# Two-layer trunk: gated convolution and three attention branches, then convolutional gated FFN

A Trainium2 kernel in Tile, and a series of changes to it. Each change is traced through the code, then its result is given.

Each layer projects normalised activations with weights and activations split into F32R high and low parts, so a product is three matmuls accumulated in one PSUM tile. PSUM is shared by two tags, `mm` and `aux`, of four one-bank tiles each. The end of the RMS normalisation, the convolution with its layer normalisation and the attentions are Python generators in `self.side`; `tick()` advances each by one step between main-stream matmuls, which fixes the order in which their instructions are traced. RMS normalisation is deferred: a sum of squares in `sqacc` becomes `rstd` for the token-major evacuations, and `RB`, a broadcast of it, scales the channel-major results. Tile adds the waits between engines, and a tile's slot passes on when all accesses to its previous owner are done.

## The inputs

The reference program's inputs, by name, type and shape:

~~~text
x: float32 [1, 512, 1024]
g_mix: float32 [2, 1024]
w_in: float32 [2, 1024, 6656]
gate_b: float32 [2, 4, 1024]
a_conv_w: float32 [2, 31, 256]
a_conv_b: float32 [2, 256]
a_ln_g: float32 [2, 256]
a_ln_b: float32 [2, 256]
na_qn: float32 [2, 64]
na_kn: float32 [2, 64]
na_rpb: float32 [2, 4, 15, 31]
dil_qn: float32 [2, 64]
dil_kn: float32 [2, 64]
swa_qn: float32 [2, 64]
swa_kn: float32 [2, 64]
swa_sink: float32 [2, 4]
w_branch: float32 [2, 4, 256, 1024]
w_out: float32 [2, 1024, 1024]
g_ffn: float32 [2, 1024]
w_up: float32 [2, 1024, 5632]
ffn_conv_w: float32 [2, 3, 5632]
ffn_conv_b: float32 [2, 5632]
w_down: float32 [2, 2816, 1024]
~~~

## The kernel

This version passes the check below.

~~~python
from contextlib import ExitStack
from itertools import chain
import numpy as np
import concourse.bass as bass
from concourse import mybir
F32 = mybir.dt.float32
F32R = mybir.dt.float32r
I32 = mybir.dt.int32
AF = mybir.ActivationFunctionType
ALU = mybir.AluOpType
AX = mybir.AxisListType
PSUM = bass.MemoryType.PSUM
P = 128
L = 2
D = 1024
S = 512
KT = D // P
NB = S // P
DFF = 2816
NF = DFF // P
EPS = 1e-6
BIG = 1e30
EB = 4
LAG = 3
_PAR = {}
_npar = 0
for _n, _w in (('g_mix', 8), ('g_ffn', 8), ('gate_b', 32), ('a_conv_w', 62), ('a_conv_b', 2), ('ln_g', 2),
               ('ln_b', 2), ('ffn_conv_w', 132), ('ffn_conv_b', 44), ('qkg', 6), ('ropeg', 64), ('sink', 4)):
    _PAR[_n] = _npar
    _npar += _w
NPAR = _npar
C_ID, C_ONE, C_DIL, C_SWA, C_COS, C_SIN = 0, 128, 136, 1032, 1416, 1480
NCST = 1544
WARM = 9
PHASE = 24
ORDER = (1, 2, 3, 0)
COL_A, COL_NA, COL_DIL, COL_SWA = 4096, 4608, 5376, 6144
def weight_units():
    units = []
    tok = lambda *cols: units.extend(('in_t', (cols, k, 2), 1024) for k in range(0, 8, 2))
    tok((COL_NA, 512))
    tok((COL_NA + 512, 256), (COL_DIL + 512, 256))
    tok((COL_DIL, 512))
    for j in (2, 0, 3, 1):
        units.append(('in_d', COL_A + j * P, 1024))
    tok((COL_SWA, 512))
    for n in ORDER:
        for d in range(8):
            units.append(('in_d', n * D + d * P, 1024))
            if d in (2, 6):
                units.append(('branch', (n, d // 4), 1024))
    for d in range(8):
        units.append(('out', d, 1024))
    for i in range(NF):
        units.append(('up', i * P, 1024))
        units.append(('up', DFF + i * P, 1024))
    for m in range(8):
        for k0, kn in ((0, 8), (8, 7), (15, 7)):
            units.append(('down', (m, k0, kn), kn * P))
    return units
UNITS = weight_units()
WLEN = sum(u[2] for u in UNITS) * P
def pack_weights(w_in, w_branch, w_out, w_up, w_down):
    out = np.empty((L, WLEN), np.float32)
    for l in range(L):
        off = 0
        for kind, a, n in UNITS:
            dst = out[l, off:off + n * P]
            off += n * P
            if kind == 'in_t':
                cols, k0, kn = a
                src = np.concatenate([w_in[l][k0 * P:(k0 + kn) * P, c:c + w] for c, w in cols], 1)
                src = src.reshape(kn, P, 512).transpose(1, 0, 2)
            elif kind == 'branch':
                b, h = a
                src = w_branch[l][b].reshape(2, P, 8, P)[:, :, 4 * h:4 * h + 4].transpose(1, 2, 0, 3)
            elif kind == 'down':
                m, k0, kn = a
                src = w_down[l][k0 * P:(k0 + kn) * P, m * P:(m + 1) * P].reshape(kn, P, P).transpose(1, 0, 2)
            else:
                w, c = {'in_d': (w_in, a), 'up': (w_up, a), 'out': (w_out, 0 if kind != 'out' else a * P)}[kind]
                src = w[l][:, c:c + P].reshape(8, P, P).transpose(1, 0, 2)
            dst.reshape(src.shape)[...] = src
    return out
def pack_params(i):
    out = np.empty((L, P, NPAR), np.float32)
    def put(l, name, arr):
        out[l, :, _PAR[name]:_PAR[name] + arr.shape[1]] = arr
    for l in range(L):
        put(l, 'g_mix', i['g_mix'][l].reshape(8, P).T)
        put(l, 'g_ffn', i['g_ffn'][l].reshape(8, P).T)
        put(l, 'gate_b', i['gate_b'][l].reshape(32, P).T)
        put(l, 'a_conv_w', i['a_conv_w'][l].reshape(31, 2, P).transpose(2, 1, 0).reshape(P, 62))
        put(l, 'a_conv_b', i['a_conv_b'][l].reshape(2, P).T)
        put(l, 'ln_g', i['a_ln_g'][l].reshape(2, P).T)
        put(l, 'ln_b', i['a_ln_b'][l].reshape(2, P).T)
        put(l, 'ffn_conv_w', i['ffn_conv_w'][l].reshape(3, 44, P).transpose(2, 1, 0).reshape(P, 132))
        put(l, 'ffn_conv_b', i['ffn_conv_b'][l].reshape(44, P).T)
        cols, rope = [], []
        for name in ('na_qn', 'na_kn', 'dil_qn', 'dil_kn', 'swa_qn', 'swa_kn'):
            g = i[name][l]
            if not name.startswith('na'):
                rope.append(g[:16])
                g = np.concatenate([np.ones(16, np.float32), g[16:]])
            cols.append(np.concatenate([g, g]))
        put(l, 'qkg', np.stack(cols, 1))
        put(l, 'ropeg', np.broadcast_to(np.concatenate(rope), (P, 64)))
        put(l, 'sink', np.broadcast_to(i['swa_sink'][l], (P, 4)))
    return out
def na_tables(rpb):
    c_of = np.arange(S) // 8
    r_of = np.arange(S) % 8
    parts = []
    pad = np.concatenate([rpb.reshape(L, 4, -1), np.full((L, 4, 1), -BIG, np.float32)], -1)
    for blk, k0, k1 in ((1, 0, 384), (0, 0, 256), (3, 256, 512)):
        q = blk * P + np.arange(P)
        k = np.arange(k0, k1)
        cq, rq, ck, rk = c_of[q][:, None], r_of[q][:, None], c_of[k][None], r_of[k][None]
        cs = np.clip(cq - 8, 0, 48)
        ok = (ck >= cs) & (ck < cs + 16)
        idx = np.where(ok, (rk - rq + 7) * 31 + np.where(ok, ck - cq + 15, 0), 15 * 31)
        parts.append(pad[:, :, idx])
    return np.ascontiguousarray(np.concatenate(parts, -1), np.float32)
def constants():
    c = np.zeros((P, NCST), np.float32)
    c[:, C_ID:C_ID + P] = np.eye(P)
    c[:, C_ONE:C_ONE + 8] = 1.0
    p = np.arange(P)[:, None]
    d = np.arange(896)[None] - p - 384
    cnt = (np.abs(d) <= 64).astype(int) + ((d % 4 == 0) & (np.abs(d) <= 256)) + (d % 16 == 0)
    c[:, C_DIL:C_DIL + 896] = np.where(cnt > 0, np.log(np.maximum(cnt, 1)), -BIG)
    d = np.arange(384)[None] - P - p
    c[:, C_SWA:C_SWA + 384] = np.where(np.abs(d) <= 128, 0.0, -BIG)
    inv = np.power(500000.0, -(np.arange(0, 16, 2) / 16.0)).astype(np.float32)
    ang = (np.arange(S, dtype=np.float32)[:, None] * inv[None]).astype(np.float32).astype(np.float64)
    cos, sin = np.cos(ang), np.sin(ang)
    c[:, C_COS:C_COS + 64] = np.concatenate([cos, cos], 1).reshape(NB, P, 16).transpose(1, 0, 2).reshape(P, 64)
    c[:, C_SIN:C_SIN + 64] = np.concatenate([sin, -sin], 1).reshape(NB, P, 16).transpose(1, 0, 2).reshape(P, 64)
    return c
class Trunk:
    LOOK = 2
    def __init__(self, nc, tc, xT, W, PAR, TB, CST, out):
        self.nc, self.tc = nc, tc
        self.xT, self.W, self.PAR, self.TB, self.CST, self.out = xT, W, PAR, TB, CST, out
    def weights(self, upto, ahead=3000, parts=1, queue=None):
        nc = self.nc
        while self.w_emitted < min(upto, len(self.w_list)):
            l, off, n = self.w_list[self.w_emitted]
            with self.tc.high_priority(offset=ahead):
                raw = self.wpool.tile([P, 1024], F32, name="w_raw", tag="w_raw", bufs=2)
                hi = self.wpool.tile([P, 1024], F32R, name="w_hi", tag="w_hi", bufs=3)
                lo = self.wpool.tile([P, 1024], F32R, name="w_lo", tag="w_lo", bufs=3)
                src = self.W[l, off:off + n * P].rearrange("(p c) -> p c", p=P)
                for i in range(parts):
                    s = slice(i * n // parts, (i + 1) * n // parts)
                    (queue or nc.sync).dma_start(raw[:, s], src[:, s])
                for i in range(parts):
                    s = slice(i * n // parts, (i + 1) * n // parts)
                    nc.scalar.activation(hi[:, s], raw[:, s], AF.Copy)
                    nc.vector.tensor_tensor(lo[:, s], raw[:, s], hi[:, s].bitcast(F32), ALU.subtract)
            self.w_ready.append((hi, lo))
            self.w_emitted += 1
    def unit(self):
        self.weights(self.w_used + self.LOOK)
        self.w_used += 1
        return self.w_ready.pop(0)
    def mm(self):
        return self.psum.tile([P, 512], F32, name="mm", tag="mm", bufs=4)
    def aux(self):
        return self.psum.tile([P, 512], F32, name="aux", tag="aux", bufs=4)
    def prod(self, ps, wh, wl, xh, xl, start, stop):
        mm = self.nc.tensor.matmul
        mm(ps, lhsT=wh, rhs=xh, start=start, stop=False)
        mm(ps, lhsT=wh, rhs=xl, start=False, stop=False)
        self.last_mm = mm(ps, lhsT=wl, rhs=xh, start=False, stop=stop)
    def after_mm(self, ins):
        info = mybir.DependencyInfo(mybir.DependencyClass.NoSync, mybir.DependencyReason.SCHED_ONLY)
        self.tc.add_manual_dep(ins.ins, self.last_mm.ins.name, info, reason="pace")
    def block(self, ps):
        hi, lo = self.unit()
        for k in range(KT):
            s = slice(k * P, (k + 1) * P)
            self.prod(ps, hi[:, s], lo[:, s], self.Xh[k], self.Xl[k], k == 0, k == KT - 1)
            if k == KT // 2 - 1:
                self.tick()
    def rsqrt(self, pool, x, shape, y):
        v = self.nc.vector
        ii = pool.tile(shape, I32, name="rs_i", tag="rs_i", bufs=2)
        q = pool.tile(shape, F32, name="rs_q", tag="rs_q", bufs=2)
        v.tensor_single_scalar(ii, x.bitcast(I32), 1, ALU.logical_shift_right)
        v.tensor_scalar(y.bitcast(I32), ii, -1.0, float(0x5f3759df), ALU.mult, ALU.add)
        for _ in range(3):
            v.scalar_tensor_tensor(q, y, -0.5, y, ALU.mult, ALU.mult)
            v.tensor_tensor(q, q, x, ALU.mult)
            v.scalar_tensor_tensor(y, q, 1.5, y, ALU.add, ALU.mult)
    def par(self, name, i, rows=slice(None)):
        c = _PAR[name] + i
        return self.prm[rows, c:c + 1]
    def start_norm(self, g):
        self.norm_g = g
        self.sqacc = self.norm.tile([P, S + PHASE], F32, name="sqacc", tag="RB", bufs=1)[:, :S]
        self.Xh, self.Xl = [], []
    def norm_tile(self, d, xn, pool):
        nc = self.nc
        g = self.par(self.norm_g, d)
        xh = self.xpool.tile([P, S], F32R, name=f"xh{d}", tag=f"xh{d}", bufs=1)
        xl = self.xpool.tile([P, S], F32R, name=f"xl{d}", tag=f"xl{d}", bufs=1)
        nc.scalar.activation(xh, xn, AF.Copy, scale=g)
        nc.vector.scalar_tensor_tensor(xl, xn, g, xh.bitcast(F32), ALU.mult, ALU.subtract)
        self.Xh.append(xh)
        self.Xl.append(xl)
        if d == 0:
            nc.scalar.activation(self.sqacc, xn, AF.Square)
        else:
            sq = pool.tile([P, S], F32, name="sq", tag="sq", bufs=2)
            nc.scalar.activation(sq, xn, AF.Square)
            nc.vector.tensor_tensor(self.sqacc, self.sqacc, sq, ALU.add)
    def finish_norm(self, delay):
        nc = self.nc
        sqacc = self.sqacc
        self.rstd = self.norm.tile([P, NB], F32, name="rstd", tag="rstd", bufs=2)
        rstd = self.rstd
        def work():
            for _ in range(delay):
                yield
            ps = self.mm()
            for b in range(NB):
                nc.tensor.matmul(ps[:, b:b + 1], lhsT=sqacc[:, b * P:(b + 1) * P],
                                 rhs=self.cst[:, C_ONE:C_ONE + 1], start=True, stop=True)
            v = self.norm.tile([P, NB], F32, name="ms", tag="ms", bufs=2)
            nc.vector.tensor_scalar(v, ps[:, 0:NB], 1.0 / D, EPS, ALU.mult, ALU.add)
            self.rsqrt(self.norm, v, [P, NB], rstd)
            dg = self.scratch()
            for b in range(NB):
                nc.vector.tensor_scalar(dg[:, b * P:(b + 1) * P], self.ident, 0.0, rstd[:, b:b + 1], ALU.mult, ALU.add)
            yield
            yield
            ps = self.aux()
            for b in range(NB):
                t = slice(b * P, (b + 1) * P)
                nc.tensor.matmul(ps[:, t], lhsT=dg[:, t], rhs=self.ident, start=True, stop=True)
            self.RB = self.norm.tile([P, S + PHASE], F32, name="RB", tag="RB", bufs=1)[:, :S]
            nc.scalar.activation(self.RB, ps, AF.Copy)
            yield
        self.side.append(work())
    def glu(self):
        nc = self.nc
        for j in range(2):
            u = self.gp.tile([P, 542], F32, name="cv", tag="cv", bufs=4)
            nc.gpsimd.memset(u[:, 0:15], 0.0)
            nc.gpsimd.memset(u[:, 527:542], 0.0)
            ps = self.mm()
            self.block(ps)
            t = self.gp.tile([P, S], F32, name="t1", tag="t1", bufs=2)
            nc.vector.tensor_tensor(t, ps, self.RB, ALU.mult)
            th = self.gp.tile([P, S], F32, name="th", tag="th", bufs=3)
            nc.scalar.activation(th, t, AF.Tanh, scale=0.5)
            self.tick()
            ps = self.mm()
            self.block(ps)
            a = self.gp.tile([P, S], F32, name="t1", tag="t1", bufs=2)
            nc.vector.scalar_tensor_tensor(a, ps, 0.5, self.RB, ALU.mult, ALU.mult)
            nc.vector.scalar_tensor_tensor(u[:, 15:527], th, 1.0, a, ALU.add, ALU.mult)
            self.tick()
            self.glu_u.append(u)
    def conv(self):
        nc = self.nc
        v = nc.vector
        accs = []
        for j in range(2):
            u = self.glu_u[j]
            acc = self.gp.tile([P, 542], F32, name="cv", tag="cv", bufs=4)[:, :S]
            w = lambda t: self.par('a_conv_w', j * 31 + t)
            v.tensor_scalar(acc, u[:, 0:S], w(0), self.par('a_conv_b', j), ALU.mult, ALU.add)
            for t in range(1, 31):
                self.after_mm(v.scalar_tensor_tensor(acc, u[:, t:t + S], w(t), acc, ALU.mult, ALU.add))
                if t % 5 != 2:
                    yield
            accs.append(acc)
        yield
        mv = self.norm.tile([P, NB, 2], F32, name="mv", tag="mv", bufs=1)
        st = self.norm.tile([P, NB, 6], F32, name="bst", tag="bst", bufs=1)
        pss = []
        for h in range(2):
            ps = self.aux()
            for b in range(2):
                for j in range(2):
                    tb = 2 * h + b
                    nc.tensor.transpose(out=ps[:, (b * 2 + j) * P:(b * 2 + j + 1) * P],
                                        in_=accs[j][:, tb * P:(tb + 1) * P], identity=self.ident)
            for b in range(2):
                v.bn_stats(st[:, 2 * h + b, :], ps[:, b * 256:(b + 1) * 256])
                v.bn_aggr(mv[:, 2 * h + b, :], st[:, 2 * h + b, :])
            pss.append(ps)
        ve = self.norm.tile([P, NB], F32, name="ms", tag="ms", bufs=2)
        v.tensor_scalar(ve, mv[:, :, 1], 1.0, EPS, ALU.mult, ALU.add)
        r = self.norm.tile([P, NB], F32, name="rln", tag="rln", bufs=1)
        self.rsqrt(self.norm, ve, [P, NB], r)
        yield
        uns = []
        for h in range(2):
            un = self.gp.tile([P, 542], F32, name="cv", tag="cv", bufs=4)
            for b in range(2):
                tb = 2 * h + b
                v.tensor_scalar(un[:, b * 256:(b + 1) * 256], pss[h][:, b * 256:(b + 1) * 256], mv[:, tb, 0:1],
                                r[:, tb:tb + 1], ALU.subtract, ALU.mult)
            uns.append(un)
        for _ in range(2):
            yield
        yh, yl = self.y_tiles()
        for j in range(2):
            ps = self.aux()
            for tb in range(NB):
                nc.tensor.transpose(out=ps[:, tb * P:(tb + 1) * P],
                                    in_=uns[tb // 2][:, (tb % 2) * 256 + j * P:(tb % 2) * 256 + (j + 1) * P],
                                    identity=self.ident)
            z = self.gp.tile([P, 542], F32, name="cv", tag="cv", bufs=4)
            nc.scalar.activation(z[:, :S], ps, AF.Identity, scale=self.par('ln_g', j), bias=self.par('ln_b', j))
            th = self.gp.tile([P, S], F32, name="th", tag="th", bufs=3)
            nc.scalar.activation(th, z[:, :S], AF.Tanh, scale=0.5)
            v.scalar_tensor_tensor(z[:, :S], th, 1.0, z[:, :S], ALU.add, ALU.mult)
            nc.scalar.activation(yh[:, j, :], z[:, :S], AF.Copy, scale=0.5)
            v.scalar_tensor_tensor(yl[:, j, :], z[:, :S], 0.5, yh[:, j, :].bitcast(F32), ALU.mult, ALU.subtract)
            yield
        self.Y[0] = (yh, yl)
    def y_tiles(self):
        return [self.gp.tile([P, 2, S], F32R, name=n, tag=n, bufs=2) for n in ("yh", "yl")]
    def token_major(self, evac, banks=None):
        pss = [(banks or self.mm)() for _ in range(NB)]
        mm = self.nc.tensor.matmul
        def prods(b, k):
            t, s = slice(b * P, (b + 1) * P), slice((k % 2) * S, (k % 2 + 1) * S)
            mm(pss[b], lhsT=self.Xh[k][:, t], rhs=hi[:, s], start=k == 0, stop=False)
            mm(pss[b], lhsT=self.Xh[k][:, t], rhs=lo[:, s], start=False, stop=False)
            self.last_mm = mm(pss[b], lhsT=self.Xl[k][:, t], rhs=hi[:, s], start=False, stop=k == KT - 1)
        for k in range(KT - 2):
            if k % 2 == 0:
                hi, lo = self.unit()
            for b in range(NB):
                prods(b, k)
            self.tick()
        hi, lo = self.unit()
        for b in range(NB):
            prods(b, KT - 2)
            prods(b, KT - 1)
            if not banks:
                evac(b, pss[b])
            if b % 2 == 1:
                self.tick()
        if banks:
            for b in range(NB):
                evac(b, pss[b])
    def qk_stats(self, Q, nq, nk, rope):
        nc = self.nc
        v = nc.vector
        H = nq + nk
        ss = self.ap.tile([P, NB, 8], F32, name="ss", tag="ss", bufs=2)
        for b in range(NB):
            sq = self.ap.tile([P, S], F32, name="sqq", tag="e", bufs=EB)
            nc.scalar.activation(sq[:, :H * 64], Q[b][:, :H * 64], AF.Square)
            v.tensor_reduce(ss[:, b, :H], sq[:, :H * 64].rearrange("p (h e) -> p h e", e=64), AX.X, ALU.add)
        v.tensor_scalar(ss[:, :, :H], ss[:, :, :H], 1.0 / 64, EPS, ALU.mult, ALU.add)
        rn = self.rsqrt8(ss, H)
        Qv = [q[:, :H * 64].rearrange("p (h e) -> p h e", e=64) for q in Q]
        if rope is not None:
            g = nc.gpsimd
            for b in range(NB):
                A = self.ap.tile([P, 8, 16], F32, name="rA", tag="rA", bufs=1)
                B = self.ap.tile([P, 8, 16], F32, name="rB", tag="rB", bufs=1)
                for t, h0, h1 in ((rope, 0, nq), (rope + 1, nq, H)):
                    x = Qv[b][:, h0:h1, 0:16]
                    c = self.rope_c[t][:, b, :].unsqueeze(1).broadcast_to([P, h1 - h0, 16])
                    s = self.rope_s[t][:, b, :].unsqueeze(1).broadcast_to([P, h1 - h0, 16])
                    g.tensor_tensor(A[:, h0:h1], x, c, ALU.mult)
                    g.tensor_tensor(B[:, h0:h1], x, s, ALU.mult)
                g.tensor_tensor(Qv[b][:, :, 0:8], A[:, :H, 0:8], B[:, :H, 8:16], ALU.add)
                g.tensor_tensor(Qv[b][:, :, 8:16], A[:, :H, 8:16], B[:, :H, 0:8], ALU.add)
        for b in range(NB):
            v.tensor_tensor(Qv[b], Qv[b], rn[:, b, :H].unsqueeze(2).broadcast_to([P, H, 64]), ALU.mult)
        return Q, Qv
    def qk_norm(self, Q, Qv, nq, nk, gcol):
        nc = self.nc
        v = nc.vector
        QS, KH, KL = (self.ap.tile([P, 4, S], F32R, name=n, tag=n, bufs=1) for n in ("QS", "KH", "KL"))
        self.qk = (QS, KH, KL)
        halves = (slice(0, 64), slice(64, 128))
        nat = lambda t: t.rearrange("p (r c) -> p c r", r=8) if gcol == 0 else t
        ord_ = lambda t: t.rearrange("p (c r) -> p c r", r=8) if gcol == 0 else t
        def pair(j):
            ps = self.aux()
            for b in range(NB):
                nc.tensor.transpose(out=ps[:, b * P:(b + 1) * P], in_=Q[b][:, j * P:(j + 1) * P],
                                    identity=self.ident)
            return ps
        def split(ps, rows, g, hi, lo):
            src = nat(ps[rows])
            nc.scalar.activation(ord_(hi), src, AF.Copy, scale=g)
            v.scalar_tensor_tensor(ord_(lo), src, g, ord_(hi.bitcast(F32)), ALU.mult, ALU.subtract)
        gq, gk = self.qg[:, gcol:gcol + 1], self.qg[:, gcol + 1:gcol + 2]
        steps = [[] for _ in range(4)]
        for j in range(nk // 2):
            steps[0 if gcol == 0 else j].append(('k', j))
        for j in range(nq // 2):
            steps[1 if gcol == 0 else nk // 2 + j].append(('q', j))
        for todo in steps:
            for what, j in todo:
                ps = pair(j if what == 'q' else nq // 2 + j)
                for e, (rows, oth) in enumerate((halves, halves[::-1])):
                    h = 2 * j + e
                    if what == 'q':
                        split(ps, rows, gq[rows], QS[rows, h], QS[oth, h])
                        continue
                    split(ps, rows, gk[rows], KH[rows, h], KL[rows, h])
                    for t in (KH.bitcast(F32), KL.bitcast(F32)):
                        nc.sync.dma_start(t[oth, h], t[rows, h])
            yield
    def rsqrt8(self, ss, H):
        x = ss[:, :, :H]
        v = self.nc.vector
        y = self.ap.tile([P, NB, 8], F32, name="r8_y", tag="r8_y", bufs=2)
        q = self.ap.tile([P, NB, 8], F32, name="r8_q", tag="r8_q", bufs=1)
        yy, q = y[:, :, :H], q[:, :, :H]
        ii = q.bitcast(I32)
        v.tensor_single_scalar(ii, x.bitcast(I32), 1, ALU.logical_shift_right)
        v.tensor_scalar(yy.bitcast(I32), ii, -1.0, float(0x5f3759df), ALU.mult, ALU.add)
        for _ in range(3):
            v.scalar_tensor_tensor(q, yy, -0.5, yy, ALU.mult, ALU.mult)
            v.tensor_tensor(q, q, x, ALU.mult)
            v.scalar_tensor_tensor(yy, q, 1.5, yy, ALU.add, ALU.mult)
        return y
    def new_Q(self):
        return [self.ap.tile([P, S], F32, name="Q", tag="Q", bufs=4) for _ in range(NB)]
    def new_V(self):
        return self.ap.tile([P, NB, 4, P], F32R, name="V", tag="V", bufs=2)
    def evac_v(self, V, b, ps, nh):
        nc = self.nc
        s = self.rstd[:, b:b + 1]
        src = ps.rearrange("p (h e) -> p h e", e=64)
        nc.scalar.activation(V[:, :nh, 0:64], src, AF.Copy, scale=s)
        nc.vector.scalar_tensor_tensor(V[:, :nh, 64:128], src, s, V[:, :nh, 0:64].bitcast(F32), ALU.mult,
                                       ALU.subtract)
    def evac_q(self, Q, n=S):
        def evac(b, ps):
            self.nc.scalar.activation(Q[b][:, :n], ps[:, :n], AF.Copy, scale=self.rstd[:, b:b + 1])
        return evac
    def project_qk(self, rope, banks=None):
        Q = self.new_Q()
        self.token_major(self.evac_q(Q), banks)
        return self.qk_stats(Q, 4, 4, rope)
    def project_v(self, Vn, Vd):
        vn = [self.ap.tile([P, 2, 4, P], F32R, name=n, tag=n, bufs=2) for n in ("pth", "ptl")]
        turn = self.dram.tile([S // 8, 8, 4 * P], F32, name="turn", tag="turn", bufs=1)
        def evac(b, ps):
            t = vn[b // 2][:, b % 2]
            self.evac_v(t, b, ps[:, :256], 4)
            for e in range(2):
                self.nc.sync.dma_start(turn[:, 2 * b + e],
                                       t[64 * e:64 * e + 64].bitcast(F32).rearrange("p h x -> p (h x)"))
            self.evac_v(Vd[:, b], b, ps[:, 256:], 4)
        self.token_major(evac)
        self.nc.sync.dma_start(Vn.bitcast(F32).rearrange("p b h x -> p b (h x)"),
                               turn.rearrange("(b c) r x -> (c r) b x", b=NB))
    def project_swa(self, V):
        Q = self.new_Q()
        copy = self.evac_q(Q, 384)
        def evac(b, ps):
            copy(b, ps)
            self.evac_v(V[:, b], b, ps[:, 384:512], 2)
        self.token_major(evac)
        return self.qk_stats(Q, 4, 2, 2)
    def attention(self, l, kind, V, yi):
        nc = self.nc
        v = nc.vector
        QS, KH, KL = self.qk
        yh, yl = self.y_tiles()
        half = lambda e: slice(64 * e, 64 * e + 64)
        blocks = lambda i: (0, 4) if kind == 'dil' else (max(0, i - 1), min(4, i + 2))
        tabs, yfs, pts = {}, {}, {}
        def scores(h, i):
            hk = h // 2 if kind == 'swa' else h
            if kind == 'na' and i == 0:
                tab = self.ap.tile([P, 896], F32, name="tab", tag="tab", bufs=1)
                nc.sync.dma_start(tab, self.TB[l, h])
                tabs[h] = tab
            k0, k1 = blocks(i)
            n = (k1 - k0) * P
            ps = self.aux()
            q = QS[:, h, i * P:(i + 1) * P]
            nc.tensor.matmul(ps[:, :n], lhsT=q, rhs=KH[:, hk, k0 * P:k1 * P], start=True, stop=False)
            nc.tensor.matmul(ps[:, :n], lhsT=q, rhs=KL[:, hk, k0 * P:k1 * P], start=False, stop=True)
            if kind == 'na':
                o = {0: 384, 3: 640}.get(i, 0)
                bias = tabs[h][:, o:o + n]
            elif kind == 'dil':
                bias = self.cst[:, C_DIL + 384 - P * i:C_DIL + 896 - P * i]
            else:
                o = C_SWA + (P if i == 0 else 0)
                bias = self.cst[:, o:o + n]
            e = self.ap.tile([P, S], F32, name="e", tag="e", bufs=EB)
            mx = self.ap.tile([P, 1], F32, name="mx", tag="rl", bufs=4)
            nm = self.ap.tile([P, 1], F32, name="nm", tag="nm", bufs=4)
            init = self.par('sink', h) if kind == 'swa' else -3e38
            v.tensor_tensor_reduce(out=e[:, :n], in0=ps[:, :n], in1=bias, scale=1.0, scalar=init,
                                   op0=ALU.add, op1=ALU.max, accum_out=mx)
            nc.scalar.activation(nm, mx, AF.Copy, scale=-1.0)
            ls = self.ap.tile([P, 1], F32, name="ls", tag="ls", bufs=4)
            nc.scalar.activation(e[:, :n], e[:, :n], AF.Exp, bias=nm, accum_out=ls)
            if kind == 'swa':
                sk = self.ap.tile([P, 1], F32, name="sk", tag="sk", bufs=4)
                nc.scalar.activation(sk, self.par('sink', h), AF.Exp, bias=nm)
                v.tensor_tensor(ls, ls, sk, ALU.add)
            rl = self.ap.tile([P, 1], F32, name="rl", tag="rl", bufs=4)
            v.reciprocal(rl, ls)
            nc.scalar.activation(e[:, :n], e[:, :n], AF.Copy, scale=rl)
            return e
        def transposes(h, i, e):
            hf, u = i // 2, i % 2
            if u == 0:
                pts[h, hf] = [self.ap.tile([P, 4, 256], F32R, name=n, tag=n, bufs=2) for n in ("pth", "ptl")]
            pth, ptl = pts[h, hf]
            k0, k1 = blocks(i)
            n = (k1 - k0) * P
            ps = self.aux()
            for kb in range(k1 - k0):
                nc.tensor.transpose(out=ps[:, kb * P:(kb + 1) * P], in_=e[:, kb * P:(kb + 1) * P],
                                    identity=self.ident)
            src = ps[:, :n].rearrange("p (k q) -> p k q", q=P)
            K0 = 0 if kind == 'dil' else hf
            ks = slice(k0 - K0, k1 - K0)
            qs = slice(u * P, (u + 1) * P)
            nc.scalar.activation(pth[:, ks, qs], src, AF.Copy)
            v.tensor_tensor(ptl[:, ks, qs], src, pth[:, ks, qs].bitcast(F32), ALU.subtract)
        def values(h, hf):
            hk = h // 2 if kind == 'swa' else h
            pth, ptl = pts.pop((h, hf))
            full = slice(0, 256)
            if kind == 'dil':
                K0, kbs = 0, [(kb, full) for kb in range(4)]
            else:
                K0, kbs = hf, [(0, full), (1, full), (2, slice(P, 256))]
                if hf == 1:
                    kbs = [(1, full), (2, full), (0, slice(0, P))]
            po = self.aux()
            for n, (kb, qs) in enumerate(kbs):
                vs = V[:, K0 + kb, hk, :]
                nc.tensor.matmul(po[:, qs], lhsT=vs, rhs=pth[:, kb, qs], start=n == 0, stop=False)
                nc.tensor.matmul(po[:, qs], lhsT=vs, rhs=ptl[:, kb, qs], start=False, stop=n == len(kbs) - 1)
            if h % 2 == 0 and hf == 0:
                yfs[h // 2] = self.ap.tile([P, S], F32, name="yf", tag="yf", bufs=1)
            yf = yfs[h // 2]
            tmp = self.ap.tile([64, 256], F32, name="ytmp", tag="ytmp", bufs=1)
            nc.scalar.activation(tmp, po[64:128, :256], AF.Copy)
            v.tensor_tensor(yf[half(h % 2), hf * 256:(hf + 1) * 256], po[0:64, :256], tmp, ALU.add)
            if h % 2 == 1 and hf == 1:
                j = h // 2
                s_, oh, ol = yf, yh[:, j, :], yl[:, j, :]
                if kind == 'na':
                    s_ = yf.rearrange("p (c r) -> p r c", r=8)
                    oh, ol = (t.rearrange("p (r c) -> p r c", r=8) for t in (oh, ol))
                nc.scalar.activation(oh, s_, AF.Copy)
                v.tensor_tensor(ol, s_, oh.bitcast(F32), ALU.subtract)
        items = [(h, i) for h in range(4) for i in range(NB)]
        es, n = {}, len(items)
        for t in range(n + LAG + 2):
            if t >= LAG + 3 and (t - LAG) % 2 == 1:
                h, i = items[t - LAG - 3]
                values(h, i // 2)
            if LAG <= t < n + LAG:
                transposes(*items[t - LAG], es.pop(t - LAG))
            if t < n:
                es[t] = scores(*items[t])
            if t == n + LAG + 1:
                self.Y[yi] = (yh, yl)
            yield 'free' if t == n - 2 else None
    def gates(self, n):
        nc = self.nc
        v = nc.vector
        ths = []
        for d in range(8):
            ps = self.mm()
            self.block(ps)
            t1 = self.gp.tile([P, S], F32, name="t1", tag="t1", bufs=2)
            v.tensor_tensor(t1, ps, self.RB, ALU.mult)
            th = self.gp.tile([P, S], F32, name="th", tag="th", bufs=3)
            nc.scalar.activation(th, t1, AF.Tanh, scale=0.5, bias=self.gbh[:, n * 8 + d:n * 8 + d + 1])
            ths.append(th)
            self.tick()
            if d in (2, 6):
                bu = self.unit()
            if d >= 2:
                self.branch(n, d - 2, bu, ths[d - 2])
        for d in (6, 7):
            self.branch(n, d, bu, ths[d])
    def branch(self, n, d, bu, th):
        nc = self.nc
        v = nc.vector
        while self.Y[n] is None:
            self.tick()
        yh, yl = self.Y[n]
        ps = self.mm()
        for k in range(2):
            s = slice(((d % 4) * 2 + k) * P, ((d % 4) * 2 + k + 1) * P)
            self.prod(ps, bu[0][:, s], bu[1][:, s], yh[:, k, :], yl[:, k, :], k == 0, k == 1)
        if n == ORDER[0]:
            m = self.gp.tile([P, S], F32, name="mx", tag="mx", bufs=8)
            self.mixed.append(m)
            v.scalar_tensor_tensor(m, th, 1.0, ps, ALU.add, ALU.mult)
            return
        m = self.mixed[d]
        t = self.gp.tile([P, S], F32, name="t1", tag="t1", bufs=2)
        v.scalar_tensor_tensor(t, th, 1.0, ps, ALU.add, ALU.mult)
        (v if n == ORDER[3] and d >= 6 else nc.gpsimd).tensor_tensor(m, m, t, ALU.add)
        if n == ORDER[3]:
            mh = self.op.tile([P, S], F32R, name=f"mh{d}", tag=f"mh{d}", bufs=1)
            ml = self.op.tile([P, S], F32R, name=f"ml{d}", tag=f"ml{d}", bufs=1)
            nc.scalar.activation(mh, m, AF.Copy, scale=0.5)
            v.scalar_tensor_tensor(ml, m, 0.5, mh.bitcast(F32), ALU.mult, ALU.subtract)
            self.MH.append((mh, ml))
    def tick(self):
        for g in list(self.side):
            with self.tc.issue_after(self.last_mm.ins):
                r = next(g, 'end')
            if r == 'end':
                self.side.remove(g)
            if r in ('end', 'free') and g is self.head:
                self.head = None
                self.activate()
        return bool(self.side)
    def activate(self):
        if self.head is None and self.waiting:
            self.head = self.waiting.pop(0)
            self.side.append(self.head)
    def queue(self, g):
        self.waiting.append(g)
        self.activate()
    def finish(self, g):
        while g in self.side or g in self.waiting:
            self.tick()
    def update(self, d, ps, pool, last):
        nc = self.nc
        xr = pool.tile([P, S], F32, name="xr", tag="xr", bufs=2)
        nc.sync.dma_start(xr, self.xres[d])
        xn = pool.tile([P, S], F32, name="xn", tag="xn", bufs=2)
        nc.vector.tensor_tensor(xn, ps, xr, ALU.add)
        if last:
            nc.sync.dma_start(self.out[d], xn)
        else:
            nc.sync.dma_start(self.xnew[d], xn)
            self.norm_tile(d, xn, pool)
    def new_res(self):
        return [self.dram.tile([P, S], F32, name=f"res{d}", tag=f"res{d}", bufs=2) for d in range(KT)]
    def ffn(self):
        nc = self.nc
        v = nc.vector
        U = []
        for i in range(4):
            u = self.fp.tile([P, 514 + (4 * PHASE if i == 3 else 0)], F32, name=f"U{i}", tag=f"U{i}", bufs=1)
            nc.gpsimd.memset(u[:, 0:1], 0.0)
            nc.gpsimd.memset(u[:, 513:514], 0.0)
            U.append(u)
        F = []
        for i in range(NF):
            ys, pss = [], []
            for s in range(2):
                pss.append(self.mm())
                self.block(pss[s])
                self.tick()
            for s in range(2):
                c = i + s * NF
                ps = pss[s]
                u = U[(2 * i + s) % 4]
                v.tensor_tensor(u[:, 1:513], ps, self.RB, ALU.mult)
                y = self.fp.tile([P, S], F32, name=f"cy{s}", tag=f"cy{s}", bufs=2)
                w = lambda t: self.par('ffn_conv_w', c * 3 + t)
                nc.scalar.activation(y, u[:, 1:513], AF.Identity, scale=w(1), bias=self.par('ffn_conv_b', c))
                v.scalar_tensor_tensor(y, u[:, 0:512], w(0), y, ALU.mult, ALU.add)
                v.scalar_tensor_tensor(y, u[:, 2:514], w(2), y, ALU.mult, ALU.add)
                ys.append(y)
                if s == 0:
                    th = self.fp.tile([P, S], F32, name="fth", tag="fth", bufs=2)
                    nc.scalar.activation(th, y, AF.Tanh, scale=0.5)
                    v.scalar_tensor_tensor(y, th, 1.0, y, ALU.add, ALU.mult)
            f = ys[1]
            v.tensor_tensor(f, f, ys[0], ALU.mult)
            fh = self.fp.tile([P, S], F32R, name=f"fh{i}", tag=f"fh{i}", bufs=1)
            fl = self.fp.tile([P, S], F32R, name=f"fl{i}", tag=f"fl{i}", bufs=1)
            nc.scalar.activation(fh, f, AF.Copy, scale=0.5)
            v.scalar_tensor_tensor(fl, f, 0.5, fh.bitcast(F32), ALU.mult, ALU.subtract)
            F.append((fh, fl))
        return F
    def run(self):
        nc, tc = self.nc, self.tc
        with ExitStack() as st:
            pool = lambda name, **k: st.enter_context(tc.tile_pool(name=name, bufs=1, **k))
            self.const = pool("const")
            self.xpool = pool("xparts")
            self.wpool = pool("weights")
            self.norm = pool("norm")
            self.psum = pool("psum", space=PSUM)
            self.dram = pool("dram", space=bass.MemoryType.DRAM)
            self.w_list = []
            for l in range(L):
                off = 0
                for _, _, n in UNITS:
                    self.w_list.append((l, off, n))
                    off += n * P
            self.w_emitted = self.w_used = 0
            self.w_ready = []
            self.side, self.waiting, self.head = [], [], None
            self.cst = self.const.tile([P, NCST], F32, name="cst", tag="cst", bufs=1)
            self.ident = self.cst[:, C_ID:C_ID + P]
            self.prm = self.const.tile([P, NPAR], F32, name="prm", tag="prm", bufs=1)
            warm = self.const.tile([P, 1], F32, name="warm", tag="warm", bufs=1)
            nc.vector.memset(warm, 0.0)
            nc.scalar.activation(warm, warm, AF.Exp)
            with tc.tile_pool(name="first", bufs=1, reuse_waits="tile") as first:
                z = first.tile([P, S], F32R, name="zero", tag="zero", bufs=1)
                nc.gpsimd.memset(z.bitcast(F32), 0.0)
                ps = self.aux()
                for i in range(WARM):
                    nc.tensor.matmul(ps, lhsT=z[:, :P], rhs=z, start=True, stop=True)
                self.start_norm('g_mix')
                for d in range(KT):
                    xn = first.tile([P, S], F32, name="xn", tag="xn", bufs=8)
                    nc.sync.dma_start(xn, self.xT[d])
                    if d == 0:
                        nc.sync.dma_start(self.prm[:, 0:16], self.PAR[0][:, 0:16])
                        self.weights(1, 0, 2, nc.scalar)
                    self.norm_tile(d, xn, first)
                    if d in (1, 3):
                        self.weights(2 + d // 2, 0)
                    if d == 2:
                        nc.sync.dma_start(self.prm[:, 16:], self.PAR[0][:, 16:])
                nc.sync.dma_start(self.cst, self.CST)
                self.finish_norm(7)
            self.xres = [self.xT[d] for d in range(KT)]
            for l in range(L):
                self.layer(l)
    def load_prm(self, l):
        self.prm = self.const.tile([P, NPAR], F32, name="prm", tag="prm", bufs=1)
        self.nc.sync.dma_start(self.prm, self.PAR[l])
    def layer(self, l):
        tc = self.tc
        last = l == L - 1
        self.Y, self.mixed, self.MH, self.glu_u = [None] * 4, [], [], []
        with tc.tile_pool(name="gate", bufs=1, reuse_waits="tile") as self.gp:
            with tc.tile_pool(name="attn", bufs=1, reuse_waits="tile") as self.ap:
                self.scratch = lambda: self.gp.tile([P, S], F32, name="dg", tag="t1", bufs=2)
                late = lambda n: iter([None] * n)
                Q = self.project_qk(None, self.aux)
                self.derive_params()
                V = self.new_V()
                self.queue(chain(late(3 if l else 5), self.qk_norm(*Q, 4, 4, 0), self.attention(l, 'na', V, 1)))
                Vd = self.new_V()
                self.project_v(V, Vd)
                Q = self.project_qk(0)
                self.queue(chain(self.qk_norm(*Q, 4, 4, 2), self.attention(l, 'dil', Vd, 2)))
                self.glu()
                self.side.append(self.conv())
                V = self.new_V()
                Q = self.project_swa(V)
                self.queue(chain(self.qk_norm(*Q, 4, 2, 4), self.attention(l, 'swa', V, 3)))
                for n in ORDER[:3]:
                    self.gates(n)
                while self.side:
                    self.tick()
            with tc.tile_pool(name="outp", bufs=1, reuse_waits="tile") as self.op:
                self.gates(ORDER[3])
                self.xnew = self.new_res()
                self.start_norm('g_ffn')
                for d in range(0, KT, 2):
                    cuts = (0, KT - 2, KT) if d == 0 else (0, KT)
                    pss, ws = [self.mm(), self.mm()], []
                    for k0, k1 in zip(cuts, cuts[1:]):
                        for e in range(2):
                            if k0 == 0:
                                ws.append(self.unit())
                            hi, lo = ws[e]
                            for k in range(k0, k1):
                                s = slice(k * P, (k + 1) * P)
                                self.prod(pss[e], hi[:, s], lo[:, s], self.MH[k][0], self.MH[k][1], k == 0,
                                          k == KT - 1)
                            if k1 == KT:
                                self.update(d + e, pss[e], self.op, False)
                self.xres = self.xnew
                self.finish_norm(1)
        with tc.tile_pool(name="ffn", bufs=1, reuse_waits="tile") as self.fp:
            self.scratch = lambda: self.fp.tile([P, S], F32, name="dg", tag="cy0", bufs=2)
            F = self.ffn()
            if not last:
                self.load_prm(l + 1)
                self.xnew = self.new_res()
                self.start_norm('g_mix')
            for m in range(KT):
                ps = self.mm()
                for k0, kn in ((0, 8), (8, 7), (15, 7)):
                    hi, lo = self.unit()
                    for j in range(kn):
                        k = k0 + j
                        s = slice(j * P, (j + 1) * P)
                        self.prod(ps, hi[:, s], lo[:, s], F[k][0], F[k][1], k == 0, k == NF - 1)
                self.update(m, ps, self.fp, last)
            if not last:
                self.xres = self.xnew
                self.finish_norm(1)
    def derive_params(self):
        nc = self.nc
        gb = self.const.tile([P, 32], F32, name="gbh", tag="gbh", bufs=2)
        o = _PAR['gate_b']
        nc.vector.tensor_scalar(gb, self.prm[:, o:o + 32], 0.5, None, ALU.mult)
        self.gbh = gb
        o = _PAR['qkg']
        qg = self.const.tile([P, 6], F32, name="qg", tag="qg", bufs=2)
        for t in range(6):
            nc.vector.tensor_scalar(qg[:, t:t + 1], self.prm[:, o + t:o + t + 1], 0.125 if t % 2 == 0 else 1.0,
                                    None, ALU.mult)
        self.qg = qg
        o = _PAR['ropeg']
        self.rope_c, self.rope_s = [], []
        for t in range(4):
            g = self.prm[:, o + 16 * t:o + 16 * t + 16].unsqueeze(1).broadcast_to([P, NB, 16])
            for c0, lst, nm in ((C_COS, self.rope_c, 'rc'), (C_SIN, self.rope_s, 'rs')):
                r = self.const.tile([P, NB, 16], F32, name=f"{nm}{t}", tag=f"{nm}{t}", bufs=1)
                nc.vector.tensor_tensor(r, self.cst[:, c0:c0 + 64].rearrange("p (b e) -> p b e", b=NB), g, ALU.mult)
                lst.append(r)
def kernel(**inputs):
    import concourse.bacc as _bacc
    import concourse.tile as _tile
    from concourse.bass_utils import run_bass_kernel_spmd as _run
    i = {k: np.asarray(a) for k, a in inputs.items()}
    arrays = {
        'xT': np.ascontiguousarray(i['x'][0].T.reshape(KT, P, S)),
        'W': pack_weights(i['w_in'], i['w_branch'], i['w_out'], i['w_up'], i['w_down']),
        'PAR': pack_params(i),
        'TB': na_tables(i['na_rpb']),
        'CST': constants(),
    }
    nc = _bacc.Bacc("TRN2", target_bir_lowering=False, num_devices=1)
    args = [nc.dram_tensor(k, a.shape, F32, kind="ExternalInput").ap() for k, a in arrays.items()]
    out = nc.dram_tensor("outT", (KT, P, S), F32, kind="ExternalOutput").ap()
    with _tile.TileContext(nc) as tc:
        Trunk(nc, tc, *args, out).run()
    r = _run(nc, [arrays], core_ids=[0])
    return np.ascontiguousarray(np.asarray(r.results[0]["outT"]).reshape(D, S).T).reshape(1, S, D)
~~~

## The check

Each version is built for the chip and then run in the instruction-level simulator with its race detector on. The run must end, and the outputs must be finite and agree with the reference within bounds. A version can fail by a data race (a PSUM bank conflict among them), a semaphore race, a deadlock, NaN or inf, wrong values, a read of memory that it has not written, or a refusal by the build. The simulator fills memory that was never written with NaN and refuses most reads of bytes that still belong to an earlier tile. Tile gives a tile its slot at its first write; tiles of one tag take their slots in the order in which the code first writes them, while other ready work may be reordered; a deadlock over slots is found when the kernel is built.

## Change 1, to the kernel above

~~~diff
--- before.py
+++ after.py
@@ -713,6 +713,7 @@
             warm = self.const.tile([P, 1], F32, name="warm", tag="warm", bufs=1)
             nc.vector.memset(warm, 0.0)
             nc.scalar.activation(warm, warm, AF.Exp)
+            nc.sync.dma_start(self.prm[:, 0:16], self.PAR[0][:, 0:16])
             with tc.tile_pool(name="first", bufs=1, reuse_waits="tile") as first:
                 z = first.tile([P, S], F32R, name="zero", tag="zero", bufs=1)
                 nc.gpsimd.memset(z.bitcast(F32), 0.0)
@@ -724,7 +725,6 @@
                     xn = first.tile([P, S], F32, name="xn", tag="xn", bufs=8)
                     nc.sync.dma_start(xn, self.xT[d])
                     if d == 0:
-                        nc.sync.dma_start(self.prm[:, 0:16], self.PAR[0][:, 0:16])
                         self.weights(1, 0, 2, nc.scalar)
                     self.norm_tile(d, xn, first)
                     if d in (1, 3):
@@ -742,13 +742,13 @@
     def layer(self, l):
         tc = self.tc
         last = l == L - 1
+        self.derive_params()
         self.Y, self.mixed, self.MH, self.glu_u = [None] * 4, [], [], []
         with tc.tile_pool(name="gate", bufs=1, reuse_waits="tile") as self.gp:
             with tc.tile_pool(name="attn", bufs=1, reuse_waits="tile") as self.ap:
                 self.scratch = lambda: self.gp.tile([P, S], F32, name="dg", tag="t1", bufs=2)
                 late = lambda n: iter([None] * n)
                 Q = self.project_qk(None, self.aux)
-                self.derive_params()
                 V = self.new_V()
                 self.queue(chain(late(3 if l else 5), self.qk_norm(*Q, 4, 4, 0), self.attention(l, 'na', V, 1)))
                 Vd = self.new_V()
@@ -783,7 +783,7 @@
                             if k1 == KT:
                                 self.update(d + e, pss[e], self.op, False)
                 self.xres = self.xnew
-                self.finish_norm(1)
+                self.finish_norm(0)
         with tc.tile_pool(name="ffn", bufs=1, reuse_waits="tile") as self.fp:
             self.scratch = lambda: self.fp.tile([P, S], F32, name="dg", tag="cy0", bufs=2)
             F = self.ffn()
@@ -802,7 +802,7 @@
                 self.update(m, ps, self.fp, last)
             if not last:
                 self.xres = self.xnew
-                self.finish_norm(1)
+                self.finish_norm(0)
     def derive_params(self):
         nc = self.nc
         gb = self.const.tile([P, 32], F32, name="gbh", tag="gbh", bufs=2)
~~~

The change loads `prm[:, 0:16]` before the `first` pool opens, runs `derive_params` at the top of `layer`, and starts the generators of two `finish_norm` calls one tick earlier. Two things are to be checked: whether `derive_params` reads the current layer's `prm` and rewrites `rc`/`rs` only after their last readers, and whether `finish_norm(0)` finds `sqacc` complete and free slots for its `mm`, `aux` and `scratch` tiles.

`derive_params` reads `cst` and columns of `prm` from 16 on: `gate_b` at 16, `qkg` at 292, `ropeg` at 298. The loads of `prm[:, 0:16]`, `prm[:, 16:]` and `cst` are all traced before `layer(0)`, and `load_prm(l + 1)` runs ahead of the down loop, before `layer(1)`. The `rc` and `rs` tiles have `bufs=1`; layer 0 reads them in `qk_stats` of `project_qk(0)` and `project_swa`, both traced before layer 1's rewrite, which waits for their release.

All eight `norm_tile` calls write `sqacc` before `finish_norm(0)`. In `ffn`, tick 1 takes an `mm` slot beside `pss[0]` and one of two `cy0` slots. Tick 3 takes an `aux` slot left idle by `while self.side`, and sets `self.RB` before its first read after tick 4.

In layer 1, tick 1 takes an `mm` slot freed by `update` and one of two `t1` slots. At tick 3 `pss` holds all four `aux` slots, but the remaining products need `Xh`, `Xl` and weights, and the evacuations need those products and `rstd`; none of them needs `RB`, so an evacuation frees one for `RB`.

Verdict: it passes the check.

Result: the version passed the check.

## Change 2, on top of change 1

~~~diff
--- before.py
+++ after.py
@@ -223,7 +223,7 @@
         def work():
             for _ in range(delay):
                 yield
-            ps = self.mm()
+            ps = self.aux()
             for b in range(NB):
                 nc.tensor.matmul(ps[:, b:b + 1], lhsT=sqacc[:, b * P:(b + 1) * P],
                                  rhs=self.cst[:, C_ONE:C_ONE + 1], start=True, stop=True)
~~~

The change takes the PSUM tile for the sum-of-squares matmuls in `finish_norm` from the `aux` tag instead of the `mm` tag. Two things are to be checked: whether the `RB` broadcast's later `aux` tile still gets its slot in order, and whether an `aux` slot can come free for the statistics while `project_qk(None, self.aux)` holds its accumulators until `rstd` is written.

The `RB` matmuls are traced two ticks after the statistics matmuls and read `dg`, which is built from `rstd`. Their `aux` tile therefore follows the statistics tile both in code order and by data, and that order is consistent.

In layer 0, `project_qk(None, self.aux)` makes four `aux` tiles, all first written at k = 0, so they own 4 of 4 slots. The generator from `finish_norm(7)` spends seven ticks in its delay: six in the k loop and the one after b = 1. Tick 8, after b = 3, traces the statistics matmul into a further `aux` tile.

With `banks` given, each accumulator is read by `evac` after that tick: `AF.Copy, scale=self.rstd[:, b:b + 1]`. So the statistics matmul waits for an `aux` slot; a slot comes free when `evac` has read an accumulator; `evac` waits for `rstd`; `rstd` comes from `rsqrt` on `v`; and `v` reads the statistics tile. Zero slots can come free, and the circle is closed.

Verdict: it deadlocks.

Result: the version deadlocked.

~~~text
DeadlockException: Deadlock detected!
Tile tab_771 (needed by I-772, InstDMACopy from kernel.py::483) is waiting for a slot of tag 'tab' (without tag= or offset=, a tile's tag is its name) of pool 'attn' (bufs=1); all of that tag's slots are held by tab_644.
Tile prm_6333 (needed by I-6334, InstDMACopy from kernel.py::741) is waiting for a slot of tag 'prm' (without tag= or offset=, a tile's tag is its name) of pool 'const' (bufs=1); all of that tag's slots are held by prm_73.
Tile aux_336 (needed by I-337, InstMatmult from kernel.py::228) is waiting for a slot of tag 'aux' (without tag= or offset=, a tile's tag is its name) of pool 'psum' (bufs=4); all of that tag's slots are held by aux_224, aux_225, aux_226, aux_227.
[cut]
~~~

## Change 3, to the kernel above

~~~diff
--- before.py
+++ after.py
@@ -713,19 +713,14 @@
             warm = self.const.tile([P, 1], F32, name="warm", tag="warm", bufs=1)
             nc.vector.memset(warm, 0.0)
             nc.scalar.activation(warm, warm, AF.Exp)
+            nc.sync.dma_start(self.prm[:, 0:16], self.PAR[0][:, 0:16])
             with tc.tile_pool(name="first", bufs=1, reuse_waits="tile") as first:
-                z = first.tile([P, S], F32R, name="zero", tag="zero", bufs=1)
-                nc.gpsimd.memset(z.bitcast(F32), 0.0)
-                ps = self.aux()
-                for i in range(WARM):
-                    nc.tensor.matmul(ps, lhsT=z[:, :P], rhs=z, start=True, stop=True)
                 self.start_norm('g_mix')
                 for d in range(KT):
                     xn = first.tile([P, S], F32, name="xn", tag="xn", bufs=8)
                     nc.sync.dma_start(xn, self.xT[d])
                     if d == 0:
-                        nc.sync.dma_start(self.prm[:, 0:16], self.PAR[0][:, 0:16])
-                        self.weights(1, 0, 2, nc.scalar)
+                        self.weights(1, 0, 2)
                     self.norm_tile(d, xn, first)
                     if d in (1, 3):
                         self.weights(2 + d // 2, 0)
~~~

The change removes the `zero` tile and its `WARM` matmuls, loads `prm[:, 0:16]` before the `first` pool opens, and issues the first weight unit's DMAs from `nc.sync`. Two things are to be checked: whether nothing later depends on the removed matmuls, `last_mm` and the `aux` banks included, and whether the moved loads of `prm` and `w_raw` are ordered before their readers.

The removed matmuls call `nc.tensor.matmul` directly, while `last_mm` is assigned in `prod` and in `token_major`. The first `tick()` follows the k = 0 products of `project_qk`, so `self.last_mm` exists when `issue_after` reads it. The removed `aux` tile was written and its contents left unread; without it the four `pss` tiles take the four `aux` slots. Their first products carry `start=k == 0`, and the Trainium skill (PSUM) says that such a matmul clears the written-bits of its bank and overwrites, so earlier bank contents do not matter.

`prm` belongs to the `const` pool, which is open before `first`. `norm_tile` reads `g_mix` in columns 0 to 7, inside the moved `prm[:, 0:16]` load traced ahead of it, and Tile makes the reader wait for that DMA. For `w_raw`, `queue or nc.sync` selects sync; the two DMAs fill columns 0:512 and 512:1024, and the activation and subtract of each half are traced after them on the same slices. Both loads are ordered before their readers.

Verdict: it passes the check.

Result: the version passed the check.

## Change 4, to the kernel above

~~~diff
--- before.py
+++ after.py
@@ -732,7 +732,7 @@
                     if d == 2:
                         nc.sync.dma_start(self.prm[:, 16:], self.PAR[0][:, 16:])
                 nc.sync.dma_start(self.cst, self.CST)
-                self.finish_norm(7)
+                self.finish_norm(2)
             self.xres = [self.xT[d] for d in range(KT)]
             for l in range(L):
                 self.layer(l)
@@ -742,6 +742,7 @@
     def layer(self, l):
         tc = self.tc
         last = l == L - 1
+        self.derive_params()
         self.Y, self.mixed, self.MH, self.glu_u = [None] * 4, [], [], []
         with tc.tile_pool(name="gate", bufs=1, reuse_waits="tile") as self.gp:
             with tc.tile_pool(name="attn", bufs=1, reuse_waits="tile") as self.ap:
~~~

The change starts the first `finish_norm` after two ticks instead of seven and adds a `derive_params` call at the top of `layer`, keeping the existing one after `project_qk`. Two things are to be checked: whether the second call's `gbh`, `qg`, `rc` and `rs` tiles get slots after the first call's, and whether the `RB` matmuls can wait for an `aux` slot without blocking the evacuations that free one.

`gbh` and `qg` have `bufs=2`, and `rc` and `rs` have `bufs=1`. Between the two calls of layer 0 stands `project_qk(None, self.aux)`, whose `rope` is None, so `qk_stats` skips the rope tables. The first call's tiles are thus free once written: `gbh` and `qg` take the second slot, and `rc` and `rs` follow their own writes. For their slots, layer 1's calls wait at most for the `qk_norm`, `gates` and `qk_stats` reads of layer 0 and for the earlier calls' own writes, all traced earlier. Every call gets its slots.

With delay 2, tick 3 traces the statistics into an `mm` slot, all four being free because `pss` uses `aux`, and `rstd` and `dg` follow. Tick 5, after k = 4, traces the `RB` matmuls while `pss` owns 4 of 4 `aux` slots.

`issue_after` places those matmuls behind an earlier product, leaving the products of k = 5 to 7 free to run. Each `evac` needs its finished accumulator and `rstd`, both independent of `RB`. The first evacuation frees a slot, and `RB` is read only from `glu` on.

Verdict: it passes the check.

Result: the version passed the check.

## Change 5, on top of change 1

~~~diff
--- before.py
+++ after.py
@@ -343,13 +343,9 @@
         for b in range(NB):
             prods(b, KT - 2)
             prods(b, KT - 1)
-            if not banks:
-                evac(b, pss[b])
+            evac(b, pss[b])
             if b % 2 == 1:
                 self.tick()
-        if banks:
-            for b in range(NB):
-                evac(b, pss[b])
     def qk_stats(self, Q, nq, nk, rope):
         nc = self.nc
         v = nc.vector
~~~

The change makes `token_major` evacuate each block inside the final loop whether or not `banks` is given, dropping the separate evacuation pass at the end. Two things are to be checked: whether each accumulator in `pss` has received its last product before its `evac`, and whether `rstd` is written, in both layers, before the first `evac` of `project_qk(None, self.aux)` reads it.

In the final loop `prods(b, KT - 2)` and `prods(b, KT - 1)` are traced before `evac(b, pss[b])`, and the latter ends the accumulation with `stop=k == KT - 1`. Each accumulator therefore has its last product before it is read.

`finish_norm` itself creates the `rstd` tile without writing it; its generator writes it, through `self.rsqrt`, after the delay. In layer 0 the delay is 7. `token_major` ticks six times in the k loop, a seventh time after b = 1 and an eighth after b = 3. Ticks 1 to 7 are spent on the delay's yields, so the write is traced at tick 8. By then all four `evac` calls have been traced, each with `scale=self.rstd[:, b:b + 1]`.

Tile orders a read behind writes traced before it, and here the write comes later. The evacuation of block 0 reads `rstd` bytes that have not been written. Layer 1 uses `finish_norm(0)`, whose write falls on tick 1, before its evacuations, so layer 0 is where it breaks.

Verdict: it reads memory that it has not written, or goes out of bounds.

Result: the version read memory that it had not written, or went out of bounds.

~~~text
RuntimeError: Attempt to read data for sbuf tensor rstd_187 (id: 51) accessed memory that's uninitialized
~~~

## Change 6, on top of change 3

~~~diff
--- before.py
+++ after.py
@@ -737,13 +737,13 @@
     def layer(self, l):
         tc = self.tc
         last = l == L - 1
+        self.derive_params()
         self.Y, self.mixed, self.MH, self.glu_u = [None] * 4, [], [], []
         with tc.tile_pool(name="gate", bufs=1, reuse_waits="tile") as self.gp:
             with tc.tile_pool(name="attn", bufs=1, reuse_waits="tile") as self.ap:
                 self.scratch = lambda: self.gp.tile([P, S], F32, name="dg", tag="t1", bufs=2)
                 late = lambda n: iter([None] * n)
                 Q = self.project_qk(None, self.aux)
-                self.derive_params()
                 V = self.new_V()
                 self.queue(chain(late(3 if l else 5), self.qk_norm(*Q, 4, 4, 0), self.attention(l, 'na', V, 1)))
                 Vd = self.new_V()
@@ -778,7 +778,7 @@
                             if k1 == KT:
                                 self.update(d + e, pss[e], self.op, False)
                 self.xres = self.xnew
-                self.finish_norm(1)
+                self.finish_norm(0)
         with tc.tile_pool(name="ffn", bufs=1, reuse_waits="tile") as self.fp:
             self.scratch = lambda: self.fp.tile([P, S], F32, name="dg", tag="cy0", bufs=2)
             F = self.ffn()
@@ -797,7 +797,7 @@
                 self.update(m, ps, self.fp, last)
             if not last:
                 self.xres = self.xnew
-                self.finish_norm(1)
+                self.finish_norm(0)
     def derive_params(self):
         nc = self.nc
         gb = self.const.tile([P, 32], F32, name="gbh", tag="gbh", bufs=2)
~~~

The change moves `derive_params` from after `project_qk` to the top of `layer` and removes the one-tick delay from the two `finish_norm` calls inside `layer`. Two things are to be checked: whether `prm` and `cst` are fully loaded for the current layer before `derive_params` reads them, and whether the earlier `finish_norm` work gets its `mm`, `aux` and `scratch` slots and writes `RB` after `sqacc` is read.

The parameters that `derive_params` reads lie at columns 16 to 47, 292 to 297 and 298 to 361, all inside the `prm[:, 16:]` load issued at d = 2. That load and the `cst` load are traced before `layer(0)`. For layer 1, `load_prm(l + 1)` makes a new `prm` tile and loads it whole before the down loop. Tile holds each read behind those DMAs, so both layers read complete, current parameters.

`sqacc` is finished by the eighth `norm_tile`, ahead of `finish_norm(0)`. In `ffn`, tick 1 uses an `mm` slot beside `pss[0]` and one of two `cy0` slots; tick 3 uses an `aux` slot and sets `self.RB`, and the first multiply by it comes after tick 4. In layer 1, tick 1 uses an `mm` slot and a `t1` slot; tick 3's `aux` tile waits for an evacuation, which needs `rstd` from tick 1 and its products.

`RB` and `sqacc` share tag `RB` with `bufs=1`, so the `RB` write waits until the statistics matmuls have read `sqacc`.

Verdict: it passes the check.

Result: the version passed the check.

## Change 7, on top of change 1

~~~diff
--- before.py
+++ after.py
@@ -732,7 +732,7 @@
                     if d == 2:
                         nc.sync.dma_start(self.prm[:, 16:], self.PAR[0][:, 16:])
                 nc.sync.dma_start(self.cst, self.CST)
-                self.finish_norm(7)
+                self.finish_norm(2)
             self.xres = [self.xT[d] for d in range(KT)]
             for l in range(L):
                 self.layer(l)
@@ -748,9 +748,9 @@
             with tc.tile_pool(name="attn", bufs=1, reuse_waits="tile") as self.ap:
                 self.scratch = lambda: self.gp.tile([P, S], F32, name="dg", tag="t1", bufs=2)
                 late = lambda n: iter([None] * n)
-                Q = self.project_qk(None, self.aux)
+                Q = self.project_qk(None)
                 V = self.new_V()
-                self.queue(chain(late(3 if l else 5), self.qk_norm(*Q, 4, 4, 0), self.attention(l, 'na', V, 1)))
+                self.queue(chain(late(3), self.qk_norm(*Q, 4, 4, 0), self.attention(l, 'na', V, 1)))
                 Vd = self.new_V()
                 self.project_v(V, Vd)
                 Q = self.project_qk(0)
~~~

The change starts the first `finish_norm` after two ticks, lets the first `project_qk` accumulate in `mm` tiles with evacuation inside the loop, and uses `late(3)` in both layers. Two things are to be checked: whether the statistics tile of `finish_norm` can get an `mm` slot before the evacuations that need `rstd`, and whether `qk_norm` and `attention` find their inputs and `aux` slots after the shorter delay.

`project_qk(None)` leaves `banks` at None, so `pss` is four `mm` tiles, each first written at k = 0 and together owning 4 of 4 `mm` slots. `finish_norm(2)` yields on ticks 1 and 2. Tick 3, after k = 2, traces `ps = self.mm()` and its statistics matmul, the fifth `mm` tile in write order; `issue_after` also keeps that matmul behind a product already traced.

The accumulators are read by `evac` in the final loop, with `scale=self.rstd[:, b:b + 1]`. The statistics matmul waits for an `mm` slot; a slot needs one `evac` done; `evac` waits for `rstd`; `rstd` is computed from `v`; and `v` reads the statistics tile. All four slots stay held and the circle is closed in layer 0.

The shorter delay is consistent in itself: the chain is queued after `qk_stats` has traced `Q`, spends three ticks of `project_v`, and then draws on `aux` slots that `pss` no longer occupies. But `Q` is filled by those same evacuations, so it stands behind the circle.

Verdict: it deadlocks.

Result: the version deadlocked.

~~~text
DeadlockException: Deadlock detected!
Tile mm_264 (needed by I-265, InstMatmult from kernel.py::228) is waiting for a slot of tag 'mm' (without tag= or offset=, a tile's tag is its name) of pool 'psum' (bufs=4); all of that tag's slots are held by mm_224, mm_225, mm_226, mm_227.
Tile tab_741 (needed by I-742, InstDMACopy from kernel.py::483) is waiting for a slot of tag 'tab' (without tag= or offset=, a tile's tag is its name) of pool 'attn' (bufs=1); all of that tag's slots are held by tab_605.
Tile prm_6333 (needed by I-6334, InstDMACopy from kernel.py::741) is waiting for a slot of tag 'prm' (without tag= or offset=, a tile's tag is its name) of pool 'const' (bufs=1); all of that tag's slots are held by prm_73.
[cut]
~~~
